# A change to a kernel

A Trainium2 kernel in raw Bass. Each change is traced through the code before it is run; then its result is given, and at the end why.

## The inputs

From the reference program:

~~~python
D_MODEL = 2048
BATCH = 1
SEQ = 512
DEPTH = 1
GRID_W = 64
CTX_LEN = 256
N_HEADS = 16
QK_NOPE = 128
QK_ROPE = 64
V_DIM = 128
Q_LORA = 512
KV_LORA = 512
ROPE_THETA = 10000.0
N_FOURIER_GROUPS = 4
FOURIER_GROUP_DIM = 256
FOURIER_DIM = N_FOURIER_GROUPS * FOURIER_GROUP_DIM
KV_END = KV_LORA + QK_ROPE
IN_SPLITS = (KV_LORA, KV_END, KV_END + Q_LORA, KV_END + Q_LORA + FOURIER_DIM,
             KV_END + Q_LORA + FOURIER_DIM + D_MODEL)
IN_DIM = KV_END + Q_LORA + FOURIER_DIM + 2 * D_MODEL
PEER_HEADS = 8
N_KEYS = 128
N_EXPERTS = N_KEYS * N_KEYS
PEER_KEY_DIM = 256
PEER_HALF = PEER_KEY_DIM // 2
PEER_TOPK = 16
Q_BLOCK = 128
TOKEN_BLOCK = 128
DEEPNORM_ALPHA = (2.0 * DEPTH) ** 0.25
DEEPNORM_BETA = (8.0 * DEPTH) ** -0.25
EPS = 1e-6
kernel_name = 'hybrid_mla_fnet_peer_dit_block'
_drawn_inputs = setup_inputs
def setup_inputs(seed: int = 0) -> dict:
    key = jax.random.key(seed)
    ks = jax.random.split(key, 24)
    L, D = DEPTH, D_MODEL
    def nrm(k, shape, s):
        return jax.random.normal(k, shape, jnp.float32) * s
    return {
        'x': nrm(ks[0], (BATCH, SEQ, D), 1.0),
        'c': nrm(ks[1], (BATCH, D), 1.0),
        'ctx': nrm(ks[2], (BATCH, CTX_LEN, D), 1.0),
        'c_ctx': nrm(ks[3], (D,), 1.0),
        'w_mod': nrm(ks[4], (L, D, 6 * D), 0.5 * D ** -0.5),
        'b_mod': nrm(ks[5], (L, 6 * D), 0.01),
        'w_in': nrm(ks[6], (L, D, IN_DIM), D ** -0.5),
        'b_in': nrm(ks[7], (L, IN_DIM), 0.01),
        'q_norm_g': 1.0 + nrm(ks[8], (L, Q_LORA), 0.01),
        'w_uq': nrm(ks[9], (L, Q_LORA, N_HEADS * (QK_NOPE + QK_ROPE)), Q_LORA ** -0.5),
        'kv_norm_g': 1.0 + nrm(ks[10], (L, KV_LORA), 0.01),
        'w_ukv': nrm(ks[11], (L, KV_LORA, N_HEADS * (QK_NOPE + V_DIM)), KV_LORA ** -0.5),
        'w_o_mla': nrm(ks[12], (L, N_HEADS * V_DIM, D), (N_HEADS * V_DIM) ** -0.5),
        'w_fourier': nrm(ks[13], (L, FOURIER_DIM, D), FOURIER_DIM ** -0.5),
        'w_out': nrm(ks[14], (L, D, D), DEEPNORM_BETA * D ** -0.5),
        'ln1_g': 1.0 + nrm(ks[15], (L, D), 0.01),
        'ln1_b': nrm(ks[16], (L, D), 0.01),
        'peer_wq': nrm(ks[17], (L, D, PEER_HEADS * PEER_KEY_DIM), D ** -0.5),
        'peer_keys': nrm(ks[18], (L, PEER_HEADS, 2, N_KEYS, PEER_HALF), PEER_HALF ** -0.5),
        'peer_u': nrm(ks[19], (L, N_EXPERTS, D), D ** -0.5),
        'peer_v': nrm(ks[20], (L, N_EXPERTS, D), DEEPNORM_BETA * PEER_HEADS ** -0.5),
        'ln2_g': 1.0 + nrm(ks[21], (L, D), 0.01),
        'ln2_b': nrm(ks[22], (L, D), 0.01),
    }
def setup_inputs(seed=0):
    import zlib
    import numpy as np
    out = dict(_drawn_inputs(seed))
    spreads = {}
    factors = {'ctx': 8.0,
     'c_ctx': 6.689,
     'b_mod': 8.0,
     'b_in': 8.0,
     'q_norm_g': 8.0,
     'w_uq': 8.0,
     'kv_norm_g': 8.0,
     'ln1_g': 29.01,
     'ln1_b': 30.325,
     'ln2_g': 30.124,
     'ln2_b': 31.216,
     'peer_wq': 8.0,
     'peer_keys': 8.0,
     'peer_u': 8.0,
     'peer_v': 8.0}
    for name, (base, spread) in spreads.items():
        noise = np.random.default_rng([zlib.crc32(name.encode()), seed]).standard_normal(out[name].shape)
        drawn = base * np.exp(spread * noise) if base else spread * noise
        out[name] = __import__('jax').numpy.asarray(drawn.astype(out[name].dtype))
    for name, factor in factors.items():
        out[name] = (out[name] * factor).astype(out[name].dtype)
    return out
~~~

## The kernel

This version passes the check below. Parts that the changes do not touch are left out, as marked.

~~~python
import concourse.bass as bass
from concourse import mybir
import numpy as np
from contextlib import ExitStack
fp32 = mybir.dt.float32
f32r = mybir.dt.float32r
u32 = mybir.dt.uint32
ALU = mybir.AluOpType
ACT = mybir.ActivationFunctionType
AX = mybir.AxisListType
P = 128
D, T, TC = 2048, 512, 256
DC, TB, CB = D // P, T // P, TC // P
# ... lines 14 to 20 left out
PH, NK, TOPK = 8, 128, 16
EPS = 1e-6
ALPHA = 2.0 ** 0.25
GRID_W = 64
C_KR = LORA
C_CQ = LORA + ROPE
C_F = C_CQ + LORA
C_GA = C_F + FD
M_SH1, M_SC1, M_G1, M_SH2, M_SC2, M_G2 = (DC * k for k in range(6))
V_C, V_CC, V_QG, V_KVG, V_BKV, V_BKR, V_BR = 0, 16, 32, 36, 40, 44, 45
V_ROWS = V_BR + 44
# ... lines 32 to 39 stand in the diff
LATE = P0 + P1
SLOTS = PH * TOPK
PAIRS = NK // 2
# ... lines 43 to 45 left out
def constants():
    ident = np.eye(P, dtype=np.float32)
# ... lines 48 to 55 left out
    col = (pos % GRID_W).astype(np.float32)
# ... lines 57 to 65 left out
    iota = np.tile(np.arange(P, dtype=np.float32), (P, 1))
    return {"k_ident": ident, "k_swap": swap, "k_rot": rot, "k_dft_t": dft_t.astype(np.float32),
            "k_dft_c": dft_c.astype(np.float32), "k_iota": iota}
class Tally:
    def __init__(self, eng, sem):
        self.eng, self.sem, self.at, self.n = eng, sem, 0, 0
    def inc(self, ins):
        ins.then_inc(self.sem, 1)
        self.at, self.n = self.at + 1, self.n + 1
    def link(self, ins):
        self.inc(ins)
        self.eng.wait_ge(self.sem, self.at)
def mm3(pe, out, lh, ll, rh, rl, first, last):
    pe.matmul(out, lh, rh, start=first, stop=False)
    pe.matmul(out, lh, rl, start=False, stop=False)
    return pe.matmul(out, ll, rh, start=False, stop=last)
def layer_kernel(nc, a, out):
    ctx = ExitStack()
    BASE = 16640
    def sb(name, kb, shape, dt=fp32):
        return nc.alloc_sbuf_tensor_at(name, shape, dt, offset=BASE + int(kb * 1024))
    def sem(name):
        return ctx.enter_context(nc.semaphore(name))
# ... lines 89 to 94 stand in the diff
        vecT = sb("vecT", 0.5, [P, V_ROWS])
        bmodT = sb("bmodT", 1, [P, 96])
        modT = sb("modT", 1.5, [P, 96, 2])
# ... lines 98 to 101 left out
        mv = sb("mv", 4.125, [P, 8, 2])
        vare = sb("vare", 4.1875, [P, 8])
        rstd = sb("rstd", 4.21875, [P, 8])
        mhalf = sb("mhalf", 4.25, [P, 8])
        rmx = sb("rmx", 4.28125, [P, 8])
        nmx = sb("nmx", 4.3125, [P, 8])
# ... lines 108 to 113 stand in the diff
        hxh, hxl = sb("hxh", 96, [P, DC, T], f32r), sb("hxl", 128, [P, DC, T], f32r)
# ... lines 115 to 163 left out
        xres = sb("xres", 56, [P, TB, D])
# ... lines 165 to 167 left out
        xn2 = sb("xn2", 160, [P, TB, D])
        h2h, h2l = sb("h2h", 104, [P, DC, T], f32r), sb("h2l", 8, [P, DC, T], f32r)
        aff2 = [sb(f"aff2_{s}", 40 + 2 * s, [P, T]) for s in range(2)]
        w2raw = [sb(f"w2raw{s}", 40 + 8 * s, [P, DC, P]) for s in range(2)]
        w2h = [sb(f"w2h{s}", 56 + 8 * s, [P, DC, P], f32r) for s in range(2)]
        w2l = [sb(f"w2l{s}", 72 + 8 * s, [P, DC, P], f32r) for s in range(2)]
        keys = sb("keys", 88, [P, 2 * PH, P])
        keyh, keyl = sb("keyh", 136, [P, 2 * PH, P], f32r), sb("keyl", 144, [P, 2 * PH, P], f32r)
        pq = [[sb(f"pq{p}{s}", 152 + 4 * s + 2 * p, [P, T], f32r) for s in range(2)] for p in range(2)]
# ... lines 177 to 195 stand in the diff
        identr = sb("identr", 203, [P, P], f32r)
# ... lines 197 to 226 stand in the diff
        q_parts = [(raw_q[:, :, :, 0:NOPE], 0, 2 * NOPE), (raw_q[:, :, :, NOPE:QK], 2 * NOPE, 2 * QK)]
        pb = [pp[k // 2][:, 512 * (k % 2):512 * (k % 2) + 512] for k in range(8)]
# ... lines 229 to 237 left out
        w_in_ = [sem(f"w_in{s}") for s in range(2)]
# ... lines 239 to 247 left out
        mu_prod, mu_red, mu_sum, mu_set = sem("mu_prod"), sem("mu_red"), sem("mu_sum"), sem("mu_set")
# ... lines 249 to 261 left out
        x1_set, x1_stored, xn2_set = sem("x1_set"), sem("x1_stored"), sem("xn2_set")
# ... lines 263 to 275 stand in the diff
        v_in = [sem(f"v_in{s}") for s in range(2)]
# ... lines 277 to 285 left out
        NPX = 49
        FIRST_ST = 9
        MG1 = 16
        MU = 2 * MG1
        WB = NPX + 4 * DC
        SS = QK ** -0.5
        @block.sync
        def _(sp):
            def row(n0, n1, src):
# ... lines 295 to 385 left out
            NM = NPX + 2 * DC
            sp.wait_ge(w_lo, NM - 1)
            sp.dma_start(wraw[1][:, :, :], wout_v[:, :, 0:P]).then_inc(w_in_[1], 16)
            sp.wait_ge(w_lo, NM)
            sp.dma_start(wraw[0][:, :, :], wout_v[:, :, P:2 * P]).then_inc(w_in_[0], 16)
            sp.wait_ge(w_used, NM)
# ... lines 392 to 399 stand in the diff
                sp.wait_ge(w_lo, 2 * i + NM)
                sp.dma_start(wraw[0][:, :, :], wout_v[:, :, bass.ds(i * (2 * P) + P, P)]).then_inc(w_in_[0], 16)
# ... lines 402 to 408 stand in the diff
            sp.wait_ge(h2_split, DC)
            sp.wait_ge(keys_turned, 4)
# ... lines 411 to 429 stand in the diff
            def route_store(n, s, k):
                if k == 0:
                    sp.wait_ge(r_set, n)
                i = slice(32 * k, 32 * k + 32)
                sp.dma_start(route_d[:, i, bass.ds(4 * (n - 16), RT)], route[s][:, i, :]).then_inc(r_stored[s], 16)
            sp.wait_ge(sc_done, 2 * PH)
# ... lines 436 to 444 left out
            def route_steps(r, first=False):
                for k in range(8):
# ... lines 447 to 450 left out
                    elif not first:
                        route_store(32 * r, 1, k)
                    pre_store(i, k % 2)
            route_steps(0, first=True)
            with sp.Fori(1, TD // RT // 2) as r:
                route_steps(r)
            for k in range(2):
                pre_load(LATE + 2 + k, k)
                route_store(GROUPS, 1, 2 * k)
                route_store(GROUPS, 1, 2 * k + 1)
                pre_store(LATE + k, k)
            with sp.Fori(LATE // 2 + 1, LATE // 2 + 3) as i:
                for s in range(2):
                    pre_load(2 * i + 2 + s, s)
                    pre_store(2 * i + s, s)
            def v_load(n, s, half):
                if not isinstance(n, int) or n >= 2:
# ... lines 468 to 470 left out
            def coef_loads(n, s, half):
                at = bass.ds(2 * n - NK * half, 2)
# ... lines 473 to 527 left out
        def _(pool):
# ... lines 529 to 557 left out
            def inv_std(k, n):
                pool.wait_ge(var_set, n)
                pool.tensor_tensor(rstd[:, k:k + 1], vare[:, k:k + 1], mhalf[:, k:k + 1], ALU.pow).then_inc(rstd_set, 1)
            for n, k in enumerate(LN_ORDER):
                inv_std(k, 4 + n)
# ... lines 563 to 572 stand in the diff
            def gather_u(k):
                if k >= 4:
                    pool.wait_ge(ring_used, k - 3)
                pool.indirect_dma_start(ring[k % 4][:, :], None, u_rows, bass.IndirectOffsetOnAxis(
                    ap=sidx[:, k:k + 1], axis=0)).then_inc(ring_in[k % 4], 16)
            def gather_v(k):
# ... lines 579 to 600 stand in the diff
                inv_std(b, 12 + b)
        @block.scalar
        def _(act):
# ... lines 604 to 606 left out
            act.activation(silu_t[:, :], vecT[:, 0:2 * DC], ACT.Exp, scale=-1.0).then_inc(silu_exp, 1)
# ... lines 608 to 616 left out
            for c in range(DC):
# ... lines 618 to 621 left out
                act.activation(affx[s][:, :], pb[s][:, :], ACT.Identity,
                               scale=modT[:, M_SC1 + c, 0:1], bias=modT[:, M_SH1 + c, 0:1])
# ... lines 624 to 784 left out
            NM, NO = NPX + 2 * DC, NPX + 3 * DC
# ... lines 786 to 798 left out
            def out_block(n, s):
# ... lines 800 to 802 left out
                act.activation(ybuf[1 - s][:, :], pb[s][:, :], ACT.Identity,
                               scale=modT[:, bass.ds(n + M_G1, 1), 0:1].rearrange("p a b -> p (a b)")).then_inc(w_out_, 1)
# ... lines 805 to 814 left out
# ... lines 815 to 828 stand in the diff
                act.wait_ge(keys_turned, k + 1)
                act.activation(keyh[:, 4 * k:4 * k + 4, :], pb[4 + k][:, :].rearrange("p (n k) -> p n k", n=4),
                               ACT.Copy).then_inc(key_hi, 1)
            act.wait_ge(x1_stored, 16 * TB)
            def q_split(b, s, at):
                act.wait_ge(w_in_[s], at)
                act.wait_ge(w_used, b - 1)
                act.activation(w2h[s][:, :, :], w2raw[s][:, :, :], ACT.Copy).then_inc(w_hi, 1)
            def q_block(n, s):
                act.wait_ge(w_used, n + NO + 1)
                if not isinstance(n, int) or n >= 2:
                    act.wait_ge(sc_done, n - 1)
                act.activation(pq[0][s][:, :], pb[s][:, :], ACT.Copy).then_inc(pq_hi, 1)
            def keep_score(n, s):
                act.wait_ge(sc_done, n + 1)
# ... lines 844 to 926 stand in the diff
                    act.wait_ge(w_used, WB + n - 1)
                act.activation(vDh[s][:, :, :], vraw[s][:, :, :], ACT.Copy).then_inc(w_hi, 1)
            def down_coef(n, s):
# ... lines 930 to 932 left out
                act.activation(coh[s][:, :, :], gel[s][:, :, :], ACT.Copy).then_inc(co_hi, 1)
# ... lines 934 to 953 left out
        def _(dve):
# ... lines 955 to 1169 left out
            def lo(dst, src, hi):
                return dve.tensor_tensor(dst, src, hi.bitcast(fp32), ALU.subtract)
# ... lines 1172 to 1187 left out
            NM, NO = NPX + 2 * DC, NPX + 3 * DC
# ... lines 1189 to 1242 left out
            def variance(k, t, parts=None):
                if parts is None:
                    parts = stats[:, k, :, :]
                    for q in range(4):
                        ins = dve.bn_stats(stats[:, k, q, :], t[:, 512 * q:512 * q + 512])
# ... lines 1248 to 1257 left out
            def norm1_out(b):
# ... lines 1259 to 1261 left out
                variance(4 + b, xres[:, b, :])
# ... lines 1263 to 1269 stand in the diff
            norm1(0)
# ... lines 1271 to 1288 left out
            def q_split(b, s):
                dve.wait_ge(w_hi, b + 1)
                lo(w2l[s][:, :, :], w2raw[s][:, :, :], w2h[s][:, :, :]).then_inc(w_lo, 1)
# ... lines 1292 to 1305 left out
            q_block(15, 0)
# ... lines 1307 to 1345 stand in the diff
                tk.link(dve.tensor_copy(bposf[:, :, :, :], bpos[:, :, :, :]))
# ... lines 1347 to 1358 stand in the diff
                tk.link(dve.reciprocal(smalls[:, 2, :], smalls[:, 1, :]))
# ... lines 1360 to 1403 stand in the diff
                dve.wait_ge(ring_in[k % 4], 16 * (at // 4) + 16)
                if k == 0:
                    dve.tensor_scalar(t, g, scoef[:, 0:1], None, ALU.mult).then_inc(ring_used, 1)
                else:
                    dve.wait_ge(ring_used, at)
# ... lines 1409 to 1504 left out
        def _(pe):
# ... lines 1506 to 1648 left out
                def turn(n):
                    pe.wait_ge(prob_set, 8 * p + n + 1)
                    if n >= 1 or not isinstance(p, int) or p > 0:
                        pe.wait_ge(pT_lo, 8 * p + n)
                    for k in range(KB):
                        mm = pe.transpose(pp[3][:, P * k:P * k + P], prob[n % 2][:, P * k:P * k + P], ident[:, :])
                    mm.then_inc(p_turned, 1)
# ... lines 1656 to 1730 left out
            NM, NO = NPX + 2 * DC, NPX + 3 * DC
# ... lines 1732 to 1830 left out
# ... lines 1831 to 1883 stand in the diff
                mm.then_inc(ch_turned, 1)
            def routing(g, s):
                pe.wait_ge(one_set, g + 1)
                if not isinstance(g, int) or g >= 2:
# ... lines 1888 to 1895 stand in the diff
                    for q in range(RI):
                        pre_quarter(2 * r + P0 + k, k, q)
                        routing(8 * r + 4 * k + q, q % 2)
            pe.wait_ge(ch_set, DB)
# ... lines 1900 to 1902 left out
            with pe.Fori(LATE // 2, NK // 2 - 1) as i:
# ... lines 1904 to 1910 stand in the diff
                    mm = mm3(pe, pb[(6 * half + j) % 8][:, :], coh[s][:, u, t], col[s][:, u, t], vDh[s][:, u, d],
# ... lines 1912 to 1916 left out
            def down_pair(n, s, half):
# ... lines 1918 to 1920 left out
# ... lines 1921 to 1927 stand in the diff
# ... lines 1928 to 1985 left out
~~~

## The check

Each version is built for the chip and then run in the instruction-level simulator with its race detector on. The run must end, and the outputs must be finite and agree with the reference within bounds. A version can fail by a data race, a semaphore race, a deadlock, NaN or inf, wrong values, a read of memory that it has not written, or a refusal by the build. The simulator fills memory that was never written with NaN and refuses most reads of bytes that still belong to an earlier tile. The race detector takes semaphore waits and drains, with what follows from them, as order. Queue order serves between TensorE's matmuls and transposes, except in the row-tile case below; on another engine it does not order a compute instruction's write after an earlier compute instruction's read, whatever the distance. It also counts as data races, when nothing orders them, two engines on one PSUM bank and 32-partition quadrant, reads included; two matmuls from different row tiles of one tiling mode into one bank and quadrant; and two Pool instructions in which different Q7 cores both read or both write the same 16 partitions, the cores being counted from each operand's start partition. A wait on an engine's compute instruction covers its earlier compute instructions. Most reads of SBUF or PSUM bytes last written under another tensor's name are refused, padding included.

## Change 1, to the kernel above

~~~diff
--- before.py
+++ after.py
@@ -32,8 +32,9 @@
 TS = P
 TD = T - TS
 DB = TD // P
-TK_FIRST, TK_REST = 8, 6
-P0 = TK_FIRST + TK_REST * DB
+TK = 10
+P0 = TK * (DB + 1)
+QD = D // 4
 RI = 4
 GROUPS = TD // 4
 P1 = GROUPS // RI
@@ -89,6 +90,7 @@
     with ctx:
         px_d = nc.dram_tensor("px_scratch", [FD // P + 2 * DC, P, T], fp32, kind="Internal").ap()
         x1_d = nc.dram_tensor("x1_scratch", [T, D], fp32, kind="Internal").ap()
+        mod_d = nc.dram_tensor("mod_scratch", [2, D], fp32, kind="Internal").ap()
         gelu_d = nc.dram_tensor("gelu_scratch", [P, NK, TD], fp32, kind="Internal").ap()
         route_d = nc.dram_tensor("route_scratch", [NK, NK, TD], fp32, kind="Internal").ap()
         ident = sb("ident", 0, [P, P])
@@ -108,6 +110,7 @@
         rsum = sb("rsum", 4.34375, [P, 8])
         rinv = sb("rinv", 4.375, [P, 8])
         silu_t = sb("silu_t", 4.5, [P, 2 * DC])
+        mod2 = sb("mod2", 4.75, [P, 2, DC])
         xtok = sb("xtok", 8, [P, TB, D])
         ctok = sb("ctok", 40, [P, CB, D])
         wm = [sb(f"wm{s}", 56 + 16 * s, [P, DC, 256]) for s in range(2)]
@@ -177,19 +180,19 @@
         score = sb("score", 168, [P, TB, 2 * PH, NK])
         sc1 = sb("tk_sc1", 40, [P, 2 * PH, NK])
         sc2 = sb("tk_sc2", 48, [P, 2 * PH, NK])
+        cand = sb("tk_cand", 40, [P, PH, 256])
+        cand2 = sb("tk_cand2", 48, [P, PH, 256])
+        pick = sb("tk_pick", 40, [P, PH * TOPK, TOPK])
         top = sb("tk_top", 56, [P, 2 * PH, TOPK])
         topi = sb("tk_topi", 57, [P, 2 * PH, TOPK], u32)
         topf = sb("tk_topf", 58, [P, 2 * PH, TOPK])
-        cand = sb("tk_cand", 59, [P, PH, 256])
-        cand2 = sb("tk_cand2", 67, [P, PH, 256])
-        best = sb("tk_best", 75, [P, PH, TOPK])
-        besti = sb("tk_besti", 75.5, [P, PH, TOPK], u32)
-        bpos = sb("tk_bpos", 76, [P, 2, PH, TOPK], u32)
-        bposf = sb("tk_bposf", 77, [P, 2, PH, TOPK])
-        pick = sb("tk_pick", 78, [P, PH * TOPK, TOPK])
-        chosen = sb("tk_chosen", 86, [P, 3, PH * TOPK])
-        smalls = sb("tk_smalls", 87.5, [P, 3, PH])
-        wait_pad = sb("wait_pad", 87.875, [P, 1])
+        best = sb("tk_best", 59, [P, PH, TOPK])
+        besti = sb("tk_besti", 59.5, [P, PH, TOPK], u32)
+        bpos = sb("tk_bpos", 60, [P, 2, PH, TOPK], u32)
+        bposf = sb("tk_bposf", 61, [P, 2, PH, TOPK])
+        chosen = sb("tk_chosen", 62, [P, 3, PH * TOPK])
+        smalls = sb("tk_smalls", 63.5, [P, 3, PH])
+        wait_pad = sb("wait_pad", 63.875, [P, 1])
         iota = sb("iota", 88, [P, P])
         chT = sb("chT", 89, [P, 3, TD])
         h2tok = sb("h2tok", 104, [P, DC, T])
@@ -197,30 +200,28 @@
         sidx = sb("sidx", 7, [P, SLOTS], u32)
         sw = sb("sw", 7.5, [P, SLOTS])
         dots, scoef = sb("dots", 206, [P, SLOTS]), sb("scoef", 206.5, [P, SLOTS])
-        chwh, chwl = sb("chwh", 200, [P, TD], f32r), sb("chwl", 201.5, [P, TD], f32r)
-        oneJe = [sb(f"oneJe{s}", 84 + 2 * s, [P, 4, P]) for s in range(2)]
-        oneI = [sb(f"oneI{s}", 40 + 2 * s, [P, 4, P], f32r) for s in range(2)]
-        oneJh = [sb(f"oneJh{s}", 44 + 2 * s, [P, 4, P], f32r) for s in range(2)]
-        oneJl = [sb(f"oneJl{s}", 48 + 2 * s, [P, 4, P], f32r) for s in range(2)]
+        oneJ = [sb(f"oneJ{s}", 40 + 2 * s, [P, 4, P]) for s in range(2)]
+        oneI = [sb(f"oneI{s}", 44 + 2 * s, [P, 4, P]) for s in range(2)]
         RT = 64
-        route = [sb(f"route{s}", (168, 52)[s], [P, NK, RT]) for s in range(2)]
-        pu = [sb(f"pu{s}", 136 + 8 * s, [P, D]) for s in range(2)]
-        pT = sb("pT", 96, [P, DC, P])
-        pTuh, pTul = sb("pTuh", 152, [P, DC, P], f32r), sb("pTul", 160, [P, DC, P], f32r)
+        route = [sb(f"route{s}", (168, 48)[s], [P, NK, RT]) for s in range(2)]
+        pu = [sb(f"pu{s}", 136 + 8 * s, [P, 4, QD]) for s in range(2)]
+        pT = [sb(f"pT{s}", 152 + 8 * s, [P, DC, P]) for s in range(2)]
+        pTul = [sb(f"pTul{s}", 152 + 8 * s, [P, DC, P], f32r) for s in range(2)]
+        pTuh = [sb(f"pTuh{s}", (96, 80)[s], [P, DC, P], f32r) for s in range(2)]
         act_g = [sb(f"act_g{s}", (5.5, 204)[s], [P, TD]) for s in range(2)]
         ring = [sb(f"ring{k}", (168, 176, 184, 56)[k], [P, D]) for k in range(4)]
         vraw = [sb(f"vraw{s}", 40 + 8 * s, [P, 2, HALF]) for s in range(2)]
         gel = [sb(f"gel{s}", 64 + 3 * s, [P, 2, TD]) for s in range(2)]
         wt = [sb(f"wt{s}", 70 + 3 * s, [P, 2, TD]) for s in range(2)]
         coh = [sb(f"coh{s}", 76 + 3 * s, [P, 2, TD], f32r) for s in range(2)]
-        col = [sb(f"col{s}", 82 + 3 * s, [P, 2, TD], f32r) for s in range(2)]
+        col = [sb(f"col{s}", (200, 82)[s], [P, 2, TD], f32r) for s in range(2)]
         vDh = [sb(f"vDh{s}", (88, 8)[s], [P, 2, HALF], f32r) for s in range(2)]
         vDl = [sb(f"vDl{s}", (192, 16)[s], [P, 2, HALF], f32r) for s in range(2)]
         ln2_g, ln2_b = sb("ln2_g_b", 24, [P, D]), sb("ln2_b_b", 32, [P, D])
         g2row = sb("g2row", 96, [P, D])
         acc = sb("acc", 104, [P, TB, D])
         xfin = sb("xfin", 136, [P, TB, D])
-        diag2 = sb("diag2", 200, [P, 4, P])
+        diag2 = sb("diag2", 85, [P, 4, P])
         affc = [sb(f"affc{s}", 5.5 + s, [P, TC]) for s in range(2)]
         pp = [ctx.enter_context(nc.psum_tensor(f"pp{k}", [P, 1024], fp32)) for k in range(4)]
         raw_q = praw_q[:, :, :].rearrange("p c (h n) -> p c h n", h=2)
@@ -263,13 +264,14 @@
         h2_turned, h2_affine, h2_hi, h2_split = (sem(n) for n in ("h2_turned", "h2_affine", "h2_hi", "h2_split"))
         keys_in, keys_turned, key_hi, key_lo = (sem(n) for n in ("keys_in", "keys_turned", "key_hi", "key_lo"))
         pq_hi, sc_done, sc_set = sem("pq_hi"), sem("sc_done"), sem("sc_set")
-        tk_chain, iota_in, tk_diff, tk_exp, tk_chosen, ch_turned, ch_set, chw_hi, chw_set = (
-            sem(n) for n in ("tk_chain", "iota_in", "tk_diff", "tk_exp", "tk_chosen", "ch_turned", "ch_set", "chw_hi", "chw_set"))
+        tk_chain, iota_in, tk_diff, tk_exp, tk_chosen, ch_turned, ch_set = (
+            sem(n) for n in ("tk_chain", "iota_in", "tk_diff", "tk_exp", "tk_chosen", "ch_turned", "ch_set"))
         one_set, r_done, r_set = sem("one_set"), sem("r_done"), sem("r_set")
         r_stored = [sem(f"r_stored{s}") for s in range(2)]
         ring_in = [sem(f"ring_in{k}") for k in range(4)]
         ring_used = sem("ring_used")
-        u_half, pre_raw = sem("u_half"), sem("pre_raw")
+        u_half = sem("u_half")
+        mod_kept, mod_in = sem("mod_kept"), sem("mod_in")
         u_in = [sem(f"u_in{s}") for s in range(2)]
         g_stored = [sem(f"g_stored{s}") for s in range(2)]
         u_turned, u_hi, u_lo, a_done, gelu_set = (sem(n) for n in ("u_turned", "u_hi", "u_lo", "a_done", "gelu_set"))
@@ -392,8 +394,18 @@
             sp.dma_start(xres[:, :, :], a["x"][0].rearrange("(b p) d -> p b d", p=P)).then_inc(res_in, 16)
             sp.wait_ge(m_lo, DC)
             sp.wait_ge(mu_red, 48)
+            sp.wait_ge(mu_set, 3)
+            for w, at in enumerate((M_SH2, M_SC2)):
+                sp.dma_start(mod_d[w].rearrange("(c p) -> p c", p=P), modT[:, at:at + DC, 0],
+                             allow_slow_non_contiguous=True).then_inc(mod_kept, 16)
             sp.dma_start(ln_g[:, :], a["ln1_g"][0:1, :].to_broadcast([P, D])).then_inc(ln_in, 16)
             sp.dma_start(ln_b[:, :], a["ln1_b"][0:1, :].to_broadcast([P, D])).then_inc(ln_in, 16)
+            sp.wait_ge(mod_kept, 32)
+            for k in range(4):
+                for w in range(2):
+                    sp.dma_start(mod2[32 * k:32 * k + 32, w, :],
+                                 mod_d[w, QD * k:QD * k + QD].rearrange("(c r) -> r c", r=32),
+                                 allow_slow_non_contiguous=True).then_inc(mod_in, 16)
             with sp.Fori(1, DC // 2) as i:
                 sp.wait_ge(w_lo, 2 * i + NM - 1)
                 sp.dma_start(wraw[1][:, :, :], wout_v[:, :, bass.ds(i * (2 * P), P)]).then_inc(w_in_[1], 16)
@@ -402,7 +414,7 @@
             for b in range(TB):
                 sp.wait_ge(x1_set, b + 1)
                 sp.dma_start(x1_d[P * b:P * b + P, :], xres[:, b, :]).then_inc(x1_stored, 16)
-            wq_v = a["peer_wq"][0].rearrange("(c p) n -> p c n", p=P)
+            wq_v = [a["peer_wq"][0][QD * k:QD * k + QD].rearrange("(c r) n -> r c n", r=32) for k in range(4)]
             NO = NM + DC
             sp.wait_ge(x1_set, TB)
             sp.dma_start(keys[:, :, :], a["peer_keys"][0].rearrange("h p k d -> k (h p) d")).then_inc(keys_in, 16)
@@ -411,19 +423,23 @@
             with sp.Fori(0, DC // 2) as i:
                 for s in (1, 0):
                     sp.wait_ge(w_lo, 2 * i + NO - s)
-                    sp.dma_start(w2raw[s][:, :, :], wq_v[:, :, bass.ds(i * (2 * P) + (1 - s) * P, P)]).then_inc(w_in_[s], 16)
+                    for k in range(4):
+                        sp.dma_start(w2raw[s][32 * k:32 * k + 32, :, :],
+                                     wq_v[k][:, :, bass.ds(i * (2 * P) + (1 - s) * P, P)]).then_inc(w_in_[s], 16)
                     mod_unit(2 * i + 49 - s, 4 - s, 2 * i + 48 - s)
             sp.wait_ge(mu_red, 64)
             sp.dma_start(iota[:, :], a["k_iota"]).then_inc(iota_in, 16)
             u_v = a["peer_u"][0].rearrange("(i j) d -> i j d", j=NK)
             v_v = a["peer_v"][0].rearrange("(i j) d -> i j d", j=NK)
-            flat = lambda t, k: t[bass.ds(k, 1)].rearrange("a j d -> (a j) d")
+            u_quarter = [u_v[:, :, QD * k:QD * k + QD].rearrange("i (b s) d -> i s b d", s=32) for k in range(4)]
             for ss in g_stored:
                 sp.sem_inc(ss, 16)
             def pre_load(i, s):
                 if not isinstance(i, int) or i >= 2:
                     sp.wait_ge(u_turned, 2 * i - 2)
-                sp.dma_start(pu[s][:, :], flat(u_v, i)).then_inc(u_in[s], 16)
+                for k in range(4):
+                    sp.dma_start(pu[s][32 * k:32 * k + 32, :, :],
+                                 u_quarter[k][bass.ds(i, 1)].rearrange("a s b d -> (a s) b d")).then_inc(u_in[s], 16)
             def pre_store(i, s):
                 sp.wait_ge(gelu_set, i + 1)
                 sp.dma_start(gelu_d[:, bass.ds(i, 1), :].rearrange("j a t -> j (a t)"), act_g[s][:, :]).then_inc(g_stored[s], 16)
@@ -563,10 +579,10 @@
             with pool.Fori(0, DC // 2) as m:
                 for s in (3, 4):
                     unit(s, 16 * m + 16)
-            def u_low(i, h):
+            def u_low(i, s, h):
                 c = slice(8 * h, 8 * h + 8)
                 pool.wait_ge(u_hi, 2 * i + h + 1)
-                pool.tensor_tensor(pTul[:, c, :], pT[:, c, :], pTuh[:, c, :].bitcast(fp32),
+                pool.tensor_tensor(pTul[s][:, c, :], pT[s][:, c, :], pTuh[s][:, c, :].bitcast(fp32),
                                    ALU.subtract).then_inc(u_lo, 1)
             u_rows = a["peer_u"][0]
             v_rows = a["peer_v"][0]
@@ -579,22 +595,17 @@
                 pool.wait_ge(ring_used, SLOTS + k - 3)
                 pool.indirect_dma_start(ring[k % 4][:, :], None, v_rows, bass.IndirectOffsetOnAxis(
                     ap=sidx[:, k:k + 1], axis=0)).then_inc(ring_in[k % 4], 16)
-            with pool.Fori(0, LATE + 2) as i:
-                u_low(i, 0)
-                u_low(i, 1)
+            with pool.Fori(0, LATE // 2) as i:
+                for s in range(2):
+                    for h in range(2):
+                        u_low(2 * i + s, s, h)
             pool.wait_ge(tk_chosen, 2)
             for ss in r_stored:
                 pool.wait_ge(ss, 64 * (TD // RT // 2) + 16)
-            k = 0
-            for i in range(LATE + 2, NK):
+            for i in range(LATE, NK):
                 for h in range(2):
-                    u_low(i, h)
-                    if k < SLOTS and (2 * i + h) % 6 != 5:
-                        gather_u(k)
-                        k += 1
-            while k < SLOTS:
-                gather_u(k)
-                k += 1
+                    u_low(i, i % 2, h)
+                    gather_u(2 * (i - LATE) + h)
             for k in range(SLOTS):
                 gather_v(k)
             for b in range(TB):
@@ -815,14 +826,14 @@
             w_split(NM + 15, 0, 16 * 50)
             out_block(14, 1)
             out_block(15, 0)
-            act.wait_ge(mu_set, 3)
+            act.wait_ge(mod_in, 16 * 8)
             for c in range(DC):
                 s = c % 2
                 act.wait_ge(h2_turned, c + 1)
                 if c >= 2:
                     act.wait_ge(h2_split, c - 1)
-                act.activation(aff2[s][:, :], pb[s][:, :], ACT.Identity, scale=modT[:, M_SC2 + c, 0:1],
-                               bias=modT[:, M_SH2 + c, 0:1]).then_inc(h2_affine, 1)
+                act.activation(aff2[s][:, :], pb[s][:, :], ACT.Identity, scale=mod2[:, 1, c:c + 1],
+                               bias=mod2[:, 0, c:c + 1]).then_inc(h2_affine, 1)
                 act.wait_ge(h2_affine, c + 1)
                 act.activation(h2h[:, c, :], aff2[s][:, :], ACT.Copy).then_inc(h2_hi, 1)
             for k in range(4):
@@ -844,83 +855,74 @@
                 act.activation(score[:, :, bass.ds(n, 1), :].rearrange("p b a k -> p b (a k)"),
                                pb[2 + s][:, :].rearrange("p (b k) -> p b k", b=TB), ACT.Copy).then_inc(sc_set, 1)
             act.wait_ge(h2_split, DC)
-            q_split(NO, 1, 16 * 49)
-            q_split(NO + 1, 0, 16 * 51)
+            q_split(NO, 1, 16 * 48 + 64)
+            q_split(NO + 1, 0, 16 * 50 + 64)
             q_block(0, 1)
             with act.Fori(0, DC // 2 - 1) as i:
-                q_split(2 * i + NO + 2, 1, 16 * i + 16 * 50)
+                q_split(2 * i + NO + 2, 1, 64 * i + 16 * 48 + 128)
                 q_block(2 * i + 1, 0)
                 keep_score(2 * i, 1)
-                q_split(2 * i + NO + 3, 0, 16 * i + 16 * 52)
+                q_split(2 * i + NO + 3, 0, 64 * i + 16 * 50 + 128)
                 q_block(2 * i + 2, 1)
                 keep_score(2 * i + 1, 0)
             q_block(15, 0)
             keep_score(14, 1)
             keep_score(15, 0)
-            def pre_copy(i, h):
+            def pre_hi(i, s, h):
                 act.wait_ge(u_turned, 2 * i + h + 1)
-                if not isinstance(i, int) or i >= 1:
-                    act.wait_ge(u_lo, 2 * i - 1 + h)
-                act.activation(pT[:, 8 * h:8 * h + 8, :], pp[h][:, :].rearrange("p (c j) -> p c j", c=8),
-                               ACT.Copy).then_inc(pre_raw, 1)
-            def pre_hi(i, h):
-                act.wait_ge(pre_raw, 2 * i + h + 1)
-                if not isinstance(i, int) or i >= 1:
-                    act.wait_ge((u_half, a_done)[h], i)
-                act.activation(pTuh[:, 8 * h:8 * h + 8, :], pT[:, 8 * h:8 * h + 8, :], ACT.Copy).then_inc(u_hi, 1)
+                if not isinstance(i, int) or i >= 2:
+                    act.wait_ge((u_half, a_done)[h], i - 1)
+                act.activation(pTuh[s][:, 8 * h:8 * h + 8, :], pT[s][:, 8 * h:8 * h + 8, :], ACT.Copy).then_inc(u_hi, 1)
             def pre_gelu(i, s):
                 act.wait_ge(a_done, i + 1)
                 act.wait_ge(g_stored[s], 8 * (i - s) + 16)
                 act.activation(act_g[s][:, :], pb[4 + s][:, 0:TD], ACT.Gelu).then_inc(gelu_set, 1)
             act.wait_ge(mu_red, 64)
             act.activation(identr[:, :], ident[:, :], ACT.Copy)
-            for h in range(2):
-                pre_copy(0, h)
-                pre_hi(0, h)
-            def top_block(i, s, exp=None):
-                pre_copy(i + 1, 0)
-                pre_hi(i + 1, 0)
+            pre_hi(0, 0, 0)
+            pre_hi(0, 0, 1)
+            pre_hi(1, 1, 0)
+            def up_block(i, s, exp=None):
+                pre_hi(i + 1, 1 - s, 1)
                 if exp is not None:
                     act.wait_ge(tk_diff, exp)
                     act.activation(best[:, :, :], best[:, :, :], ACT.Exp).then_inc(tk_exp, 1)
-                pre_copy(i + 1, 1)
+                pre_hi(i + 2, s, 0)
                 pre_gelu(i, s)
-                pre_hi(i + 1, 1)
-            for i in range(TK_FIRST):
-                top_block(i, i % 2, 1 if i == 5 else None)
-                if 2 <= i < 6:
-                    k = i - 2
-                    act.wait_ge(h2_turned, DC + k + 1)
-                    act.activation(h2tok[:, 4 * k:4 * k + 4, 0:TS],
-                                   pb[6 + k % 2][:, :].rearrange("p (c d) -> p c d", c=4), ACT.Copy).then_inc(h2_hi, 1)
+            for i in range(TK):
+                up_block(i, i % 2, 1 if i == TK - 2 else None)
+                if 6 <= i < 10:
+                    k = i - 6
+                    act.wait_ge(h2_turned, DC + 4)
+                    act.activation(h2tok[:, :, 0:TS].rearrange("p (a k) (c r) -> p k a c r", a=4, c=4)[:, k],
+                                   pb[k][:, :].rearrange("p (c a r) -> p a c r", c=4, a=4), ACT.Copy).then_inc(h2_hi, 1)
             with act.Fori(0, DB) as b:
-                for k in range(TK_REST):
-                    top_block(b * TK_REST + TK_FIRST + k, k % 2, b + 2 if k == 3 else None)
+                for k in range(TK):
+                    up_block(b * TK + TK + k, k % 2, b + 2 if k == TK - 2 else None)
             act.wait_ge(ch_set, DB)
-            act.activation(chwh[:, :], chT[:, 2, :], ACT.Copy).then_inc(chw_hi, 1)
             def keep_route(g, k, slot, q):
                 act.wait_ge(r_done, g + 1)
                 act.activation(route[slot][:, :, 4 * q:4 * q + 4].rearrange("p i t -> p t i"),
                                pb[k][:, :].rearrange("p (t i) -> p t i", t=4), ACT.Copy).then_inc(r_set, 1)
             def route_part(r):
                 for k in range(8):
-                    slot, i = k // 4, 8 * r + P0 + k
+                    slot, i, s = k // 4, 8 * r + P0 + k, k % 2
                     if k % 4 == 0:
                         act.wait_ge(r_stored[slot], 64 * r + 16)
+                    pre_hi(i + 1, 1 - s, 1)
                     for q in range(RI):
-                        if q % 2 == 1:
-                            pre_copy(i + 1, q // 2)
+                        if q == 2:
+                            pre_hi(i + 2, s, 0)
                         if q == 3:
-                            pre_gelu(i, k % 2)
-                        if q % 2 == 1:
-                            pre_hi(i + 1, q // 2)
+                            pre_gelu(i, s)
                         keep_route(32 * r + 4 * k + q, 6 + q % 2, slot, 4 * (k % 4) + q)
             with act.Fori(0, TD // RT // 2) as r:
                 route_part(r)
             with act.Fori(LATE // 2, NK // 2 - 1) as i:
                 for s in range(2):
-                    top_block(2 * i + s, s)
-            top_block(NK - 2, 0)
+                    up_block(2 * i + s, s)
+            pre_hi(NK - 1, 1, 1)
+            pre_gelu(NK - 2, 0)
             def down_v(n, s):
                 act.wait_ge(v_in[s], 8 * (n - s) + 16)
                 if not isinstance(n, int) or n >= 2:
@@ -1263,7 +1265,8 @@
             def norm2(b):
                 k = 4 + b
                 dve.wait_ge(rstd_set, 4 + LN_ORDER.index(k))
-                dve.tensor_scalar(xn2[:, b, :], xres[:, b, :], mv[:, k, 0:1], rstd[:, k:k + 1], ALU.subtract,
+                dve.tensor_scalar(xn2[:, b, :].rearrange("p (c a r) -> p a c r", a=4, r=32),
+                                  xres[:, b, :].rearrange("p (a c r) -> p a c r", a=4, r=32), mv[:, k, 0:1], rstd[:, k:k + 1], ALU.subtract,
                                   ALU.mult).then_inc(xn2_set, 1)
             dve.wait_ge(y_added, DC)
             dve.wait_ge(ln_in, 32)
@@ -1307,39 +1310,73 @@
             mod_reduce(63, 4, 1)
             mod_finish(3 * DC, DC, 6)
             G2 = 2 * PH
-            def top16(vals, spare, best_v, best_i, n, tk):
-                dve.memset(wait_pad[:, :], 0.0)
+            def best8(vals, best_v, at, n):
                 for g in range(n):
-                    ins = dve.max(best_v[:, g, 0:8], vals[:, g, :])
-                tk.link(ins)
-                dve.memset(wait_pad[:, :], 0.0)
-                for g in range(n):
+                    ins = dve.max(best_v[:, g, at:at + 8], vals[:, g, :])
+                return ins
+            def places8(vals, best_v, best_i, at, g0, g1):
+                for g in range(g0, g1):
+                    ins = dve.max_index(best_i[:, g, at:at + 8], best_v[:, g, at:at + 8], vals[:, g, :])
+                return ins
+            def strike8(vals, spare, best_v, best_i, g0, g1):
+                for g in range(g0, g1):
                     dve.max_index(best_i[:, g, 0:8], best_v[:, g, 0:8], vals[:, g, :])
                     ins = dve.match_replace(spare[:, g, :], best_v[:, g, 0:8], vals[:, g, :], -3.0e38)
-                tk.link(ins)
+                return ins
+            def pad():
                 dve.memset(wait_pad[:, :], 0.0)
-                for g in range(n):
-                    ins = dve.max(best_v[:, g, 8:16], spare[:, g, :])
-                tk.link(ins)
-                dve.memset(wait_pad[:, :], 0.0)
-                for g in range(n):
-                    ins = dve.max_index(best_i[:, g, 8:16], best_v[:, g, 8:16], spare[:, g, :])
-                tk.link(ins)
-                dve.memset(wait_pad[:, :], 0.0)
+            def u_turn(i, s, h):
+                c = slice(8 * h, 8 * h + 8)
+                dve.wait_ge(u_in[s], 32 * (i - s) + 64)
+                if not isinstance(i, int) or i >= 2:
+                    dve.wait_ge((u_half, a_done)[h], i - 1)
+                dve.transpose(pT[s][:, c, :].rearrange("p c (b j) -> p b c j", b=4),
+                              pu[s][:, :, 256 * h:256 * h + 256].rearrange("p b (c j) -> p b c j", j=32)).then_inc(u_turned, 1)
             dve.wait_ge(sc_set, G2)
+            u_turn(0, 0, 0)
+            u_turn(0, 0, 1)
+            u_turn(1, 1, 0)
             dve.wait_ge(iota_in, 16)
             LINKS = 21
-            def top_experts(b):
+            def top_experts(b, i):
                 tk = Tally(dve, tk_chain)
+                def turn(n):
+                    u_turn(i + (n + 3) // 2, (n + 3) // 2 % 2, (n + 3) % 2)
                 tk.at = b * LINKS
+                turn(0)
                 tk.link(dve.tensor_copy(sc1[:, :, :], score[:, bass.ds(b, 1), :, :].rearrange("p a g k -> p (a g) k")))
-                top16(sc1, sc2, top, topi, G2, tk)
+                pad()
+                tk.link(best8(sc1, top, 0, G2))
+                turn(1)
+                strike8(sc1, sc2, top, topi, 0, 4)
+                turn(2)
+                strike8(sc1, sc2, top, topi, 4, 8)
+                turn(3)
+                strike8(sc1, sc2, top, topi, 8, 12)
+                turn(4)
+                tk.link(strike8(sc1, sc2, top, topi, 12, 16))
+                turn(5)
+                tk.link(best8(sc2, top, 8, G2))
+                turn(6)
+                places8(sc2, top, topi, 8, 0, 8)
+                turn(7)
+                tk.link(places8(sc2, top, topi, 8, 8, 16))
                 dve.tensor_copy(topf[:, :, :], topi[:, :, :])
                 tv = top[:, :, :].rearrange("p (h w) k -> p w h k", w=2)
                 tk.link(dve.tensor_tensor(cand[:, :, :].rearrange("p h (a b) -> p h a b", a=TOPK),
                                           tv[:, 0].unsqueeze(3).to_broadcast([P, PH, TOPK, TOPK]),
                                           tv[:, 1].unsqueeze(2).to_broadcast([P, PH, TOPK, TOPK]), ALU.add))
-                top16(cand, cand2, best, besti, PH, tk)
+                turn(8)
+                tk.link(best8(cand, best, 0, PH))
+                turn(9)
+                strike8(cand, cand2, best, besti, 0, 4)
+                turn(10)
+                tk.link(strike8(cand, cand2, best, besti, 4, 8))
+                turn(11)
+                tk.link(best8(cand2, best, 8, PH))
+                turn(12)
+                tk.link(places8(cand2, best, besti, 8, 0, 8))
+                turn(13)
                 dve.tensor_scalar(bpos[:, 0, :, :], besti[:, :, :], 4, None, ALU.logical_shift_right)
                 tk.link(dve.tensor_scalar(bpos[:, 1, :, :], besti[:, :, :], 15, None, ALU.bitwise_and))
                 dve.tensor_copy(smalls[:, 0, :], best[:, :, 0])
@@ -1347,12 +1384,15 @@
                 dve.tensor_tensor(best[:, :, :], best[:, :, :], smalls[:, 0, :].unsqueeze(2).to_broadcast([P, PH, TOPK]),
                                   ALU.subtract).then_inc(tk_diff, 1)
                 for w in range(2):
+                    turn(14 + 3 * w)
                     tk.link(dve.tensor_tensor(
                         pick[:, :, :], bposf[:, w, :, :].rearrange("p h k -> p (h k)").unsqueeze(2).to_broadcast([P, PH * TOPK, TOPK]),
                         iota[:, 0:TOPK].unsqueeze(1).to_broadcast([P, PH * TOPK, TOPK]), ALU.is_equal))
+                    turn(15 + 3 * w)
                     pv = pick[:, :, :].rearrange("p (h k) m -> p h k m", h=PH)
                     tf = topf[:, :, :].rearrange("p (h w) k -> p w h k", w=2)
                     tk.link(dve.tensor_tensor(pv, pv, tf[:, w].unsqueeze(2).to_broadcast([P, PH, TOPK, TOPK]), ALU.mult))
+                    turn(16 + 3 * w)
                     tk.link(dve.tensor_reduce(chosen[:, w, :], pick[:, :, :], AX.X, ALU.add))
                 dve.wait_ge(tk_exp, b + 1)
                 tk.link(dve.tensor_reduce(smalls[:, 1, :], best[:, :, :], AX.X, ALU.add))
@@ -1360,44 +1400,51 @@
                 tk.link(dve.tensor_tensor(chosen[:, 2, :].rearrange("p (h k) -> p h k", h=PH), best[:, :, :],
                                           smalls[:, 2, :].unsqueeze(2).to_broadcast([P, PH, TOPK]), ALU.mult))
                 assert tk.n == LINKS, tk.n
-            top_experts(0)
+            top_experts(0, 0)
             dve.scalar_tensor_tensor(out=sidx[:, :], in0=chosen[:, 0, :], scalar=float(NK), in1=chosen[:, 1, :],
                                      op0=ALU.mult, op1=ALU.add).then_inc(tk_chosen, 1)
             dve.tensor_copy(sw[:, :], chosen[:, 2, :]).then_inc(tk_chosen, 1)
             with dve.Fori(0, DB) as b:
-                top_experts(b + 1)
+                top_experts(b + 1, TK * b + TK)
                 dve.sem_inc(tk_chosen, 1)
                 dve.wait_ge(ch_turned, b + 1)
                 dve.tensor_copy(chT[:, :, bass.ts(b, P)], pb[7][:, 0:3 * P].rearrange("p (w t) -> p w t", w=3)).then_inc(ch_set, 1)
-            dve.wait_ge(chw_hi, 1)
-            lo(chwl[:, :], chT[:, 2, :], chwh[:, :]).then_inc(chw_set, 1)
-            dve.wait_ge(chw_set, 1)
             def one_hots(g, s):
                 if not isinstance(g, int) or g >= 2:
                     dve.wait_ge(r_done, g - 1)
-                toks = bass.ds(4 * g, 4)
-                key = iota[:, :].unsqueeze(1).to_broadcast([P, 4, P])
-                dve.tensor_tensor(oneJe[s][:, :, :], key, chT[:, 1, toks].unsqueeze(2).to_broadcast([P, 4, P]),
-                                  ALU.is_equal).then_inc(tk_chain, 1)
-                dve.tensor_tensor(oneI[s][:, :, :], key, chT[:, 0, toks].unsqueeze(2).to_broadcast([P, 4, P]), ALU.is_equal)
-                dve.wait_ge(tk_chain, TB * LINKS + g + 1)
-                dve.tensor_tensor(oneJh[s][:, :, :], oneJe[s][:, :, :],
-                                  chwh[:, toks].bitcast(fp32).unsqueeze(2).to_broadcast([P, 4, P]), ALU.mult)
-                dve.tensor_tensor(oneJl[s][:, :, :], oneJe[s][:, :, :],
-                                  chwl[:, toks].bitcast(fp32).unsqueeze(2).to_broadcast([P, 4, P]), ALU.mult).then_inc(one_set, 1)
-            one_hots(0, 0)
-            one_hots(1, 1)
-            with dve.Fori(1, GROUPS // 2) as i:
-                one_hots(2 * i, 0)
-                one_hots(2 * i + 1, 1)
+                for t in range(4):
+                    at = bass.ds(4 * g + t, 1)
+                    dve.tensor_scalar(oneJ[s][:, t, :], iota[:, :], chT[:, 1, at], chT[:, 2, at], ALU.is_equal, ALU.mult)
+                dve.tensor_tensor(oneI[s][:, :, :], iota[:, :].unsqueeze(1).to_broadcast([P, 4, P]),
+                                  chT[:, 0, bass.ds(4 * g, 4)].unsqueeze(2).to_broadcast([P, 4, P]),
+                                  ALU.is_equal).then_inc(one_set, 1)
+            def route_block(i, s, g):
+                one_hots(g, 0)
+                one_hots(g + 1, 1)
+                u_turn(i + 1, 1 - s, 1)
+                one_hots(g + 2, 0)
+                one_hots(g + 3, 1)
+                u_turn(i + 2, s, 0)
+            route_block(P0, 0, 0)
+            route_block(P0 + 1, 1, 4)
+            with dve.Fori(1, P1 // 2) as r:
+                for s in range(2):
+                    route_block(2 * r + P0 + s, s, 8 * r + 4 * s)
             def chunks(t):
                 return t[:, :].rearrange("p (c d) -> p c d", c=DC)
-            dve.wait_ge(h2_hi, DC + 4)
-            for k in range(SLOTS):
+            def dot(k):
                 dve.wait_ge(ring_in[k % 4], 16 * (k // 4) + 16)
                 dve.scalar_tensor_tensor(out=chunks(ring[k % 4]), in0=chunks(ring[k % 4]), scalar=1.0,
                                          in1=h2tok[:, :, 0:TS], op0=ALU.mult, op1=ALU.mult,
                                          accum_out=dots[:, k:k + 1]).then_inc(ring_used, 1)
+            dve.wait_ge(h2_hi, DC + 4)
+            for i in range(LATE, NK):
+                if i + 1 < NK:
+                    u_turn(i + 1, (i + 1) % 2, 1)
+                dot(2 * (i - LATE))
+                if i + 2 < NK:
+                    u_turn(i + 2, i % 2, 0)
+                dot(2 * (i - LATE) + 1)
             def axpy(k):
                 at = SLOTS + k
                 g, t = ring[k % 4][:, :], acc[:, 0, :]
@@ -1831,53 +1878,35 @@
             mod_sum(62, 0, 6, 28)
             key_scores(DC - 1, 0)
             mod_sum(63, 1, 6, 30)
-            def pre_turn(i, s, q):
-                if q == 0:
-                    pe.wait_ge(u_in[s], 8 * (i - s) + 16)
-                if q % 2 == 0 and (not isinstance(i, int) or i >= 1):
-                    pe.wait_ge(pre_raw, 2 * i - 1 + q // 2)
-                for c in range(4 * q, 4 * q + 4):
-                    mm = pe.transpose(pb[q][:, P * (c % 4):P * (c % 4) + P], pu[s][:, P * c:P * c + P], ident[:, :])
-                if q % 2 == 1:
-                    mm.then_inc(u_turned, 1)
-            def pre_up(i, s, q):
+            def pre_quarter(i, s, q):
                 if q == 0 and (not isinstance(i, int) or i >= 2):
                     pe.wait_ge(gelu_set, i - 1)
                 if q % 2 == 0:
                     pe.wait_ge(u_lo, 2 * i + 1 + q // 2)
                 for c in range(4 * q, 4 * q + 4):
-                    mm = mm3(pe, pb[4 + s][:, 0:TD], pTuh[:, c, :], pTul[:, c, :], h2h[:, c, TS:T], h2l[:, c, TS:T],
+                    mm = mm3(pe, pb[4 + s][:, 0:TD], pTuh[s][:, c, :], pTul[s][:, c, :], h2h[:, c, TS:T], h2l[:, c, TS:T],
                              c == 0, c == DC - 1)
                 if q % 2 == 1:
                     mm.then_inc((u_half, a_done)[q // 2], 1)
-            def pre_quarter(i, s, q, last=False):
-                if not last:
-                    pre_turn(i + 1, 1 - s, q)
-                pre_up(i, s, q)
-            def pre_block(i, s, last=False):
+            def pre_block(i, s):
                 for q in range(4):
-                    pre_quarter(i, s, q, last)
+                    pre_quarter(i, s, q)
             pe.wait_ge(w_out_, NO + DC)
             pe.wait_ge(sc_set, 2 * PH)
-            for q in range(4):
-                pre_turn(0, 0, q)
             def tokens_turn(k):
-                if k >= 2:
-                    pe.wait_ge(h2_hi, DC + k - 1)
                 for c in range(4 * k, 4 * k + 4):
-                    o = pb[6 + k % 2][:, P * (c % 4):P * (c % 4) + P]
+                    o = pb[k][:, P * (c % 4):P * (c % 4) + P]
                     pe.matmul(o, h2h[:, c, 0:TS], identr[:, :], start=True, stop=False)
                     mm = pe.matmul(o, h2l[:, c, 0:TS], identr[:, :], start=False, stop=True)
                 mm.then_inc(h2_turned, 1)
             pe.wait_ge(mu_set, 4)
-            for i in range(TK_FIRST):
+            for i in range(TK):
                 pre_block(i, i % 2)
                 if 2 <= i < 6:
                     tokens_turn(i - 2)
-            pe.wait_ge(h2_hi, DC + 4)
             with pe.Fori(0, DB) as b:
-                for k in range(TK_REST):
-                    pre_block(TK_REST * b + TK_FIRST + k, k % 2)
+                for k in range(TK):
+                    pre_block(TK * b + TK + k, k % 2)
                 pe.wait_ge(tk_chosen, b + 3)
                 for w in range(3):
                     mm = pe.transpose(pb[7][:, P * w:P * w + P], chosen[:, w, :], ident[:, :])
@@ -1888,8 +1917,7 @@
                     pe.wait_ge(r_set, g - 1)
                 for t in range(4):
                     o = pb[6 + s][:, P * t:P * t + P]
-                    pe.matmul(o, oneJh[s][:, t, :], oneI[s][:, t, :], start=True, stop=False)
-                    mm = pe.matmul(o, oneJl[s][:, t, :], oneI[s][:, t, :], start=False, stop=True)
+                    mm = pe.matmul(o, oneJ[s][:, t, :], oneI[s][:, t, :], start=True, stop=True)
                 mm.then_inc(r_done, 1)
             def route_part(r):
                 for k in range(2):
@@ -1904,7 +1932,7 @@
                 for s in range(2):
                     pre_block(2 * i + s, s)
             pre_block(NK - 2, 0)
-            pre_block(NK - 1, 1, True)
+            pre_block(NK - 1, 1)
             def down_tile(s, half, j, start, stop):
                 t, d = slice(P * (j // 2), P * (j // 2) + P), slice(512 * (j % 2), 512 * (j % 2) + 512)
                 for u in range(2):
@@ -1921,7 +1949,6 @@
                 mm.then_inc(w_used, 1)
             pe.wait_ge(r_set, GROUPS)
             down_ready(0)
-            pe.wait_ge(pre_raw, 2 * NK)
             for j in range(TILES):
                 if j >= 4:
                     pe.wait_ge(gelu_set, NK - 5 + j)
~~~

### Trace

1. Hunks in order.
 - Constants: TK=10, so P0=10*4=40, GROUPS=96, P1=24, LATE=64 (before: P0=26, LATE=50); QD=512.
 - DRAM `mod_d`; SBUF `mod2` at 4.75 KB.
 - Top-k scratch packed into 40..64 KB; `cand`/`pick` share 40, `cand2` shares 48.
 - One-hots reduced to fp32 `oneJ`, `oneI` (40..48); `route[1]` to 48..80; `pu` [P,4,512]; `pT`/`pTul` share 152 and 160; `pTuh` at 96 and 80; `col[0]` 200; `diag2` 85.
 - Semaphores: `chw_*`, `pre_raw` go; `mod_kept`, `mod_in` come.
 - SP: mod scratch trip, four-part `w2raw` and `pu` loads.
 - Pool: `u_low` loops and gathers re-cut.
 - Act: affine from `mod2`, w_in counts, `pre_hi`, `h2tok` copy, route part.
 - DVE: permuted `norm2`, `u_turn`, top-k split, one-hots, dots mixed with turns.
 - PE: u transposes gone, tokens into banks 0..3, single routing matmul.

2. Does the permutation hold? `norm2` writes column c*128+a*32+r from d=512a+32c+r, so h2 chunk c has d on partition 32a+r. `wq_v[k]` row r, chunk c is 512k+32c+r, and `mod2[32k+r, w, c]` takes the same d. `u_turn` reads `pu[32k+s', b, 32c+r]`, which is u[32b+s', 512k+32c+r]. The Trainium skill's VectorE page says the transpose works in independent 32x32 blocks, so that value lands on partition 32k+r, chunk c, column 32b+s'. All four agree. `h2tok`: bank k, column c*128+a*32+r goes to chunk 4a+k, column 32c+r, d=512a+128k+32c+r. Correct.

3. Counts on w_in. Old first waits were 16*49 and 16*51, so 48 and 50 earlier increments; new 16*48+64 and 16*50+64, then 64 per trip. They agree. `u_in[s]` gains 64 per load and `32*(i-s)+64` gives 64, 128 for i=s, s+2; `pre_load` waits for both halves of block i-2, so loads of one slot do not mix.

4. `sp.wait_ge(mu_set, 3)` now stands before the wout loop. Could it stall? It follows `mu_red` 48, but the position of PE's sums and DVE's finish for that group is left out. Not decided.

5. Top-k overlays. `cand` over `sc1`: the last `sc1` read is `tk.link(strike8(... 12, 16))`. `cand2` over `sc2`: closed by the linked second `places8`. `pick` over `cand`: closed by linked `strike8(... 4, 8)`. Links: 12 up to `bposf`, 6 in the w loop, 3 after, 21 = LINKS.

6. Turn sequence. Half numbers 0,1,2 come first, then `turn(n)` gives half 2i+3+n for n=0..19. With i=0 it ends at half 22 (block 11, h=0); i=10 starts at half 23. After four calls half 82 (block 41, h=0) is done; `route_block(40)` begins with (41, h=1). No gap.

7. Exp order. Act's `up_block(8)` needs `pre_hi(9,1)`, half 19, which is n=16 and comes after `tk_diff`. Is that a cycle? DVE proceeds past `tk_diff` to n=19 before `dve.wait_ge(tk_exp, b + 1)`. n=19 needs u_half 10, block 9, whose first half needs `pre_hi(9,0)` from `up_block(7)` and gelu_set 8. Both precede exp. It closes.

8. Slot reuse. `u_turn` for block i waits u_half or a_done i-1, so PE is finished with `pTul[s]` of i-2; `pre_hi` does the same for `pTuh[s]`. The in-place Pool subtraction reads `pT` after act's read through u_hi. Closed.

9. The wait on `chw_hi` is gone; is the last `chT` copy ordered before its reads? Tokens 256..383 are first read at g=64, after `dve.wait_ge(r_done, 63)`; PE reached that through one_set increments of DVE instructions later than the copy. Earlier columns are covered by later `tk.link` waits. Closed.

10. Route part, middle block i, g its first group. `one_hots(g+2)` needs routing(g); `u_turn(i+2, s, 0)` needs u_half i+1, PE's q=1; act's `pre_hi(i+2)` stands at q==2. No cycle inside the phase. The last `route_block(63)` gives halves 129 (block 64, h=1) and 130 (block 65, h=0).

11. Pool at the seam. New loop: `with pool.Fori(0, LATE // 2) as i:` with `u_low(2 * i + s, s, h)`, so the last block is 63 and u_lo reaches 128. The old loop ran `Fori(0, LATE + 2)`, two blocks beyond. Next Pool does `pool.wait_ge(ss, 64 * (TD // RT // 2) + 16)`, that is 64*3+16=208 on both `r_stored`. Only after it comes `u_low(64, 0, 0)`.

12. Who brings `r_stored[1]` to 208? Act's `act.wait_ge(r_stored[slot], 64 * r + 16)` at r=0 shows a start of 16; each fill of a slot is four stores of 16 (slices `32*k`, k=0..3). Three fills give 16+192=208 exactly, so every store of the last fill is needed. The last fill of slot 1 is stored in SP's printed loop:
 `pre_load(LATE + 2 + k, k)`, `route_store(GROUPS, 1, 2 * k)`, `route_store(GROUPS, 1, 2 * k + 1)`, `pre_store(LATE + k, k)`.
 With k=0: pre_load(66) waits u_turned 130, met by half 129. Two stores go out, so `r_stored[1]` reaches at most 16+128+32=176. Then pre_store(64, 0) does `sp.wait_ge(gelu_set, i + 1)`, gelu_set 65. Stores 2 and 3 belong to k=1, after it on the same queue.

13. Can gelu_set reach 65? Act's `pre_gelu(64, 0)` waits a_done 65. Before it `pre_hi(66, 0, 0)` waits u_half 65. Both need PE's block 64, whose first quarter does `pe.wait_ge(u_lo, 2 * i + 1 + q // 2)` = 129. The 129th u_lo comes from Pool's `u_low(64, 0, 0)`, which is behind the wait for 208. Cycle: Pool waits for SP's stores 2 and 3, SP waits for gelu 64, act for PE, PE for Pool. The old two extra blocks supplied u_lo for LATE and LATE+1 before the wait; the new bound drops them. No timing avoids it.

14. Remaining places. The late gather/dot mix: dot(2(i-64)) needs gather after u_low(i,0), whose turn was done two trips before; consistent if reached. `oneJ` scalars are two fp32 [P,1] operands, legal by the Trainium skill's rule that two pointer scalars share a dtype. `col[0]` at 200..203 ends at `identr`. `coh[1]`/`col[1]`/`diag2` over `pTuh[1]` depend on left-out down code; they lie beyond the stall.

15. Weighing. The layout change, the counters and the packed scratch hold as far as printed. The cycle of steps 11 to 13 follows from printed waits and is met on every schedule. The unseen mu_set position could stall earlier, which would be the same kind. A build refusal over the DVE transpose pattern is only possible. The forecast is a hang at the end of the route phase: SP at gelu_set 65, Pool at `r_stored[1]` 208.

Verdict before the run: it deadlocks (chance of passing: 4 in 100).

### Result

The version deadlocked.

~~~text
DeadlockException: Deadlock detected!
simulate(): machine quiescent with 41 timeline(s) still parked — deadlock:
  core 0 I-1153: parked on SemWait { wait: SyncWait { sync_type: semaphore, id: 234, ant_name: Some("gelu_set"), wait_mode: sem_ge_imm, wait_value: Some(65), wait_reg: None }, receive_overhead_ns: 0 }
  core 0 I-14505: parked on SemWait { wait: SyncWait { sync_type: semaphore, id: 232, ant_name: Some("u_lo"), wait_mode: sem_ge_reg, wait_value: None, wait_reg: Some("PE_tmp_14502") }, receive_overhead_ns: 29 }
~~~

## Trying a fix

Steps 11 to 13 found this cycle. `gelu_set` 65 is SP's `pre_store(64, 0)`; `u_lo`, its value held in PE's register, fits `pre_quarter` of block 64, 129. Pool needs all four slot-1 stores, so SP must issue them before that wait.

~~~diff
--- before.py
+++ after.py
@@ -471,8 +471,8 @@
             with sp.Fori(1, TD // RT // 2) as r:
                 route_steps(r)
+            for k in range(4):
+                route_store(GROUPS, 1, k)
             for k in range(2):
                 pre_load(LATE + 2 + k, k)
-                route_store(GROUPS, 1, 2 * k)
-                route_store(GROUPS, 1, 2 * k + 1)
                 pre_store(LATE + k, k)
             with sp.Fori(LATE // 2 + 1, LATE // 2 + 3) as i:
~~~

`r_set` 96 needs only `u_lo` 128, so Pool reaches 208. Two more `u_low` blocks before Pool's wait would not suffice: `pre_gelu(64, 0)` stands behind `pre_hi(66, 0, 0)`, whose turn follows `dot(0)`, and that needs a gather behind the same wait. Store counts stay equal. The main risk is a hidden race at the end: `coh[1]`, `col[1]` and `diag2` lie over `pTuh[1]`, guarded only by left-out waits. Chance of passing: 62 in 100.

The patched version passed the check.

The run confirms that issuing slot 1's four stores first breaks the cycle; a chip run was not made. It cures the fault. `pre_load(LATE + 2, 0)` gives up its place before the `r_set` 96 wait. "SP must issue them before that wait" is too strong: lengthening Pool's loop and moving `dot(0)` behind `u_turn(66, 0, 0)` would by the waits also open it (not run). The overlay risk rested on left-out lines; the check reported no race there.

## Why change 1 failed

The rule is in the code: each engine takes its queue in order, so a closed circle of semaphore waits across queues never opens. Before the change Pool's longer loop kept blocks LATE and LATE+1 clear of the `r_stored` wait, and PE made the u transposes, so none stood behind a DVE `dot`. A chip would hang too (not run); the Trainium skill's hang page lists unsatisfiable waits as a cause.

The trace in hindsight. The forecast was right, and steps 11 to 13 decided it. Step 13 is incomplete: it gives `pre_hi(66, 0, 0)` only its u_half 65 wait and omits u_turned 133, which `dot(0)` also holds back; step 14 looks at the gather/dot mix without joining it to the cycle. Step 4 was left undecided on left-out lines; a run that got as far as the wait for gelu_set 65 settles that the early `mu_set` wait does not stall. The build refusal that step 15 called possible did not occur. Step 14's remark on `coh[1]`, `col[1]` and `diag2` rested on left-out lines; those overlays stand unaltered in the patched version, which passed.

To carry over. When a change puts work behind a semaphore wait, by shortening the loop before it or by moving instructions, list what every engine needs to raise that semaphore to the value waited for, including stores queued behind another wait, and check that nothing on the list stands behind that same wait.
